# A change to a kernel

A Trainium2 kernel in raw Bass. Each change is traced through the code before it is run; then its result is given, and at the end why.

## The inputs

From the reference program:

~~~python
D_MODEL = 1024
BATCH = 1
SEQ = 512
DEPTH = 2
DEC_BATCH = 8
DEC_SEQ = 1
PAST_LEN = 2048
PAGE_SIZE = 128
N_A_LAYERS = DEPTH // 2
N_B_LAYERS = DEPTH - N_A_LAYERS
HEAD_DIM = 64
D_MEM = D_MODEL // 4
N_MEM_HEADS = D_MEM // HEAD_DIM
N_MEM_TOK = 256
D_RNN = D_MODEL - D_MEM
N_LRU_BLOCKS = D_RNN // HEAD_DIM
LRU_BLOCK = D_RNN // N_LRU_BLOCKS
CONV_W = 4
LRU_C = 8.0
N_HEADS = D_RNN // HEAD_DIM
N_KV_GROUPS = 4
HEADS_PER_GROUP = N_HEADS // N_KV_GROUPS
CMP_LEN = 32
CMP_STRIDE = 16
CMP_HID = 2 * HEAD_DIM
SEL_LEN = 64
N_SEL = 16
WINDOW = 512
N_BUCKETS = 32
MAX_DISTANCE = 1024
N_GROUPS = 4
EXPERTS_PER_GROUP = 8
N_EXPERTS = N_GROUPS * EXPERTS_PER_GROUP
D_EXPERT = 128
TOP_K_IN_GROUP = 2
ALPHA = (2 * DEPTH) ** 0.25
BETA = (8 * DEPTH) ** -0.25
Q_BLOCK = 128
LN_EPS = 1e-5
NEG = -1e30
FORCE = 1e9
SCALE = HEAD_DIM ** -0.5
D_IN_A = 2 * D_RNN + D_MEM
D_IN_B = N_HEADS * HEAD_DIM + 3 * N_HEADS + D_MEM
D_KV_SHARED = 3 * 2 * N_KV_GROUPS * HEAD_DIM
~~~

The reference program's inputs, by name, type and shape:

~~~text
x_prompt: float32 [1, 512, 1024]
x_sample: float32 [8, 1, 1024]
mem_prompt: float32 [1, 256, 1024]
cache_cmp_kv: float32 [160, 128, 2, 4, 64]
cache_slc_kv: float32 [160, 128, 2, 4, 64]
cache_win_kv: float32 [8, 512, 2, 4, 64]
cache_mem_kv: float32 [2, 8, 256, 2, 4, 64]
state_lru_h: float32 [1, 8, 768]
state_conv: float32 [1, 8, 3, 768]
page_table: int32 [8, 16]
w_in_a: float32 [1, 1024, 1792]
conv_w: float32 [1, 4, 768]
conv_b: float32 [1, 768]
w_rg: float32 [1, 12, 64, 64]
b_rg: float32 [1, 768]
w_ig: float32 [1, 12, 64, 64]
b_ig: float32 [1, 768]
lru_lambda: float32 [1, 768]
w_in_b: float32 [1, 1024, 1060]
w_kv_shared: float32 [1024, 1536]
cmp_pe: float32 [2, 32, 64]
cmp_w1: float32 [2, 2048, 128]
cmp_b1: float32 [2, 128]
cmp_w2: float32 [2, 128, 64]
rel_bias: float32 [32, 12]
w_mem_kv: float32 [2, 1024, 512]
w_out: float32 [2, 1024, 1024]
ln1_g: float32 [2, 1024]
ln1_b: float32 [2, 1024]
ln2_g: float32 [2, 1024]
ln2_b: float32 [2, 1024]
w_router_g: float32 [2, 1024, 4]
b_router_g: float32 [2, 4]
w_router_e: float32 [2, 1024, 32]
b_router_e: float32 [2, 32]
w_exp_gate: float32 [2, 32, 1024, 128]
w_exp_up: float32 [2, 32, 1024, 128]
w_exp_down: float32 [2, 32, 128, 1024]
~~~

## The kernel

This version passes the check below. Parts that the changes do not touch are left out, as marked.

~~~python
import math
from contextlib import ExitStack
import numpy as np
import concourse.bass as bass
from concourse import mybir
F32 = mybir.dt.float32
I32 = mybir.dt.int32
ALU = mybir.AluOpType
ACT = mybir.ActivationFunctionType
AX = mybir.AxisListType
P = 128
D = 1024
# ... lines 13 to 73 left out
def attention_duos():
    duos = [(0, qt, "mem", pair, 0) for qt in range(QT) for pair in range(2)]
    for qt in range(QT):
        duos += [(1, qt, "nsa", pair, hh) for pair in range(2) for hh in range(HPG)]
        duos += [(1, qt, "mem", pair, 0) for pair in range(2)]
    return duos
DUOS = attention_duos()
L_DUOS = [range(0, 8), range(8, len(DUOS))]
NSA_DUOS = [d for d in L_DUOS[1] if DUOS[d][2] == "nsa"]
# ... lines 83 to 86 left out
S_ORDER = [{"nsa": ["slc", "win", "cmp"], "mem": ["mem"]}, {"nsa": ["slc", "cmp", "win"], "mem": ["mem"]}]
E_ORDER = {"nsa": [("slc", 0), ("slc", 1), ("win", 0), ("win", 1), ("cmp", 0), ("cmp", 1)],
           "mem": [("mem", 0), ("mem", 1)]}
T_ORDER = {"nsa": [("slc", 0), ("slc", 1), ("win", 0), ("win", 1), ("cmp", 0)], "mem": [("mem", 0), ("mem", 1)]}
A_ORDER = {"nsa": ["slc", "win", "cmp"], "mem": ["mem"]}
DVE_SCALED = {"nsa": [("slc", 0), ("slc", 1), ("cmp", 0), ("cmp", 1)], "mem": [("mem", 0), ("mem", 1)]}
POOL_SCALED = {"nsa": [("win", 0), ("win", 1)], "mem": []}
B_ORDER = {"nsa": ["slc", "win"], "mem": ["mem"]}
# ... lines 95 to 108 left out
def build(nc, dr):
    ctx = ExitStack()
    with ctx:
# ... lines 112 to 180 left out
        KT_ = {"slc": ar(4160, 2, TOK), "win": ar(5200, 2, TOK)}
        VT_ = {"slc": ar(6240, 5, 256), "win": ar(7520, 5, 256)}
# ... lines 183 to 388 left out
        def duo_nk(d, br):
            layer, qt, kind, pair, hh = DUOS[d]
            return {"cmp": NCP, "mem": MEM}.get(br, (qt + 1) * P)
# ... lines 392 to 394 left out
        def duo_scores(d, br, half):
            layer, qt, kind, pair, hh = DUOS[d]
# ... lines 397 to 400 left out
            if br == "cmp":
                return q, kcT[r0:r0 + 64, pair, :]
            return q, KT_[br][r0:r0 + 64, pair, 0:duo_nk(d, br)]
        def duo_bank(d, br, half):
            if br == "cmp":
                return PS[:, 7, 32 * half:32 * half + NCP]
            return PS[:, {"win": 2}.get(br, 0) + half, 0:duo_nk(d, br)]
        def duo_probs(d, br, half):
            if DUOS[d][0] == 0:
                return P_MEM0[d % 3][:, half, :]
            if br == "cmp":
                return P_CMP[d % 3][:, half, 0:NCP]
            return P_ROWS[d % 3][:, 1 if br == "win" else 0, half, 0:duo_nk(d, br)]
        def duo_turned(d, br, half):
            if DUOS[d][0] == 0:
                return PT_MEM0[:, half, :]
            if br == "cmp":
                return PT_CMP[:, half, :]
            return PT_ROWS[:, 1 if br == "win" else 0, half, :]
        def duo_value(d, br, half, kt):
            layer, qt, kind, pair, hh = DUOS[d]
# ... lines 422 to 424 left out
            if br == "cmp":
                return vcp[0:NCP, a:a + 64]
            return VT_[br][:, kt, a:a + 64]
        def duo_head(d, half):
            layer, qt, kind, pair, hh = DUOS[d]
            return (2 * pair + half) * HPG + hh
        def duo_col(d, br, half):
            return half if br == "mem" else 3 * half + ("cmp", "slc", "win").index(br)
        def duo_out(d):
            return PS[:, 6, 0:128]
        def page_fill(eng, buf, kind, b, js, free, n, landed):
            rows = buf.rearrange("p (j x) -> p j x", j=PAGES)
            for at in range(0, len(js), 8):
# ... lines 438 to 440 left out
                for j, pg in zip(part, pgs):
                    eng.dma_start(rows[:, j], dr[kind][bass.ds(pg, 1)].rearrange("o p j -> (o p) j")).then_inc(landed, 16)
# ... lines 443 to 466 left out
        def _(sp):
# ... lines 468 to 493 left out
            def mem_fills(layer, ns=range(4)):
                for n in ns:
                    kind, b0 = "kkvv"[n], 4 * (n % 2)
                    f = 4 * layer + n
                    at_least(sp, kv_used, f - 1 if n >= 2 else 0)
                    sp.dma_start(mem_half[layer][f % 2], dr["mem" + kind][layer, b0:b0 + 4].rearrange("b p x -> p b x")
# ... lines 500 to 571 left out
        def _(pool):
# ... lines 573 to 654 left out
            for i, br in enumerate(("slc", "win")):
# ... lines 656 to 658 left out
            for i, d in enumerate(NSA_DUOS):
                pool.wait_ge(coefs_ready, i + 1)
                for half in range(2):
                    c, v = duo_col(d, "win", half), duo_probs(d, "win", half)
# ... lines 663 to 669 left out
        def _(pe):
# ... lines 671 to 789 left out
                f = 4 * layer
                pe.wait_ge(dm_pt, 1 + layer)
                for b in range(B):
                    if b % 4 == 0:
                        fill_landed(pe, f + 2 + b // 4)
                    for kt in range(2):
                        for pair in range(2):
                            n = b * 4 + pair * 2
                            mm = pe.matmul(PS[:, 7, 384 + n:384 + n + 2],
                                           mem_half[layer][b // 4][:, b % 4, kt * 256 + pair * P:kt * 256 + pair * P + P],
                                           PTM[layer][:, kt, n:n + 2], start=(n == 0 and kt == 0),
                                           stop=(b == 7 and kt == 1), skip_group_check=True)
                    if b % 4 == 3:
                        mm.then_inc(kv_used, 1)
            pe.wait_ge(bd_in, 16)
            pe.wait_ge(cmp_out, 16)
            for n in range(14):
                fm_unit(C_INA + n, X, both)
                if 2 <= n < 8:
                    gates_of(n - 2)
                if n == 9:
                    pe.wait_ge(gate_sig, 12)
                    sample_scores(0)
                if n == 10:
                    sample_turn(0)
                if n == 12:
                    sample_values(0)
            def duo_s(d, br, half):
                if d >= 1 and DUOS[d - 1][2] == "mem":
                    pe.wait_ge(exp_done, count_all(E_ORDER, d - 1))
                elif d >= 1:
                    held = {"mem": ("slc", half), "cmp": ("cmp", 1)}.get(br, (br, half))
                    pe.wait_ge(max_done, count_through(E_ORDER, d - 1, held))
                q, k = duo_scores(d, br, half)
                if br == "cmp" and half == 0:
                    pe.wait_ge(s_done[1], count_through(S_ORDER[1], d, "cmp"))
                pe.matmul(duo_bank(d, br, half), q, k, start=True, stop=True).then_inc(s_done[half], 1)
            def duo_t(d, br, half):
                if br == "win":
                    pe.wait_ge(win_scaled, count_through(POOL_SCALED, d, (br, half)))
                else:
                    pe.wait_ge(scaled, count_through(DVE_SCALED, d, (br, half)))
                if half == 0:
                    at_least(pe, pt_act, count_through(A_ORDER, d, br) - 1)
                else:
                    at_least(pe, pt_dve, count_through(B_ORDER, d, br) - 1)
                for i, (a, n) in enumerate(duo_tiles(d, br)):
                    mm = pe.transpose(PS[0:n, 4 + half, a:a + P], duo_probs(d, br, half)[:, a:a + n], ident[:])
                if br == "cmp":
                    pe.wait_ge(scaled, count_through(DVE_SCALED, d, ("cmp", 1)))
                    mm = pe.transpose(PS[0:NCP, 4, P:2 * P], duo_probs(d, br, 1), ident[:])
                mm.then_inc(pt_ready, 1)
            def duo_v(d, br, first=False, last=False):
                pe.wait_ge(pt_act, count_through(A_ORDER, d, br))
                if br != "cmp":
                    pe.wait_ge(pt_dve, count_through(B_ORDER, d, br))
                if first:
                    at_least(pe, o_moved, d)
                tiles = duo_tiles(d, br)
                for kt, (a, n) in enumerate(tiles):
                    for half in range(2):
                        r0 = 64 * half
                        mm = pe.matmul(duo_out(d)[r0:r0 + 64], duo_value(d, br, half, kt),
                                       duo_turned(d, br, half)[0:n, a:a + P], start=(first and kt == 0),
                                       stop=(last and kt == len(tiles) - 1))
                if last:
                    mm.then_inc(v_done, 1)
            def duo_step(d, ds, event):
                old, new = d - 2, d + 1
                olds = DUOS[old][2] if old in ds else None
                news = DUOS[new][2] if new in ds else None
                if olds:
                    br = "slc" if olds == "nsa" else "mem"
                    duo_t(old, br, 0)
                    if event:
                        at_least(pe, ev_done, sum(v < d for v in EVENT_DUO))
                    duo_t(old, br, 1)
                if news == "mem":
                    duo_s(new, "mem", 0)
                    duo_s(new, "mem", 1)
# ... lines 870 to 886 stand in the diff
                    duo_v(old, "cmp", last=True)
                if event and d in EVENT_DUO:
                    event(EVENT_DUO.index(d))
            def prompt_attention(layer, event=None):
                ds = L_DUOS[layer]
                for d in range(ds.start - 1, ds.stop + 2):
                    duo_step(d, ds, event)
            def norm(n):
                pe.wait_ge(*((acc_done, 2 * NRT * (n // 2 + 1)) if n % 2 else (lin_dve, KT * (n // 2 + 1))))
                for hf, (a, m) in enumerate(both):
                    for k in range(KT):
                        mm = pe.matmul(PS[:, 4 + hf, 0:m], onesD[:], R[:, k, a:a + m], start=(k == 0), stop=(k == 7))
                    mm.then_inc(mu_ready, 1)
                for hf, (a, m) in enumerate(both):
                    pe.wait_ge(sqr_ready, 2 * n + hf + 1)
                    for k in range(KT):
                        mm = pe.matmul(PS[:, 6 + hf, 0:m], onesD[:], MIX[:, k, a:a + m], start=(k == 0), stop=(k == 7))
                    mm.then_inc(var_ready, 1)
            def moe(layer):
                s0 = SUPERS * layer
                def weights(t, part):
                    home, landed, nth = pair_home(layer, t, part)
                    pe.wait_ge(landed, (16 if SEQ[t] < STATIC else 32) * nth)
                    return home
                def gate_up(t, part):
                    if part == 0:
                        at_least(pe, hid_done, s0 + t - 1)
                    w = weights(t, part)
                    for k in range(4):
                        for side in range(2):
                            r0 = SLOT * side
                            mm = pe.matmul(PS[r0:r0 + SLOT, t % 2, 0:2 * P], XT[t % 2][:, 4 * part + k, r0:r0 + SLOT],
                                           w[:, side, k * 256:k * 256 + 256],
                                           start=(part == 0 and k == 0), stop=(part == 1 and k == 3))
                            if k == 3:
                                mm.then_inc(mw_used, 1)
                def turn_hidden(t):
                    pe.wait_ge(hid_done, s0 + t + 1)
                    pe.transpose(PS[:, 2 + t % 2, 0:P], hidm[t % 2], ident[:]).then_inc(ht_ready, 1)
                def down(t):
                    w = weights(t, 2)
                    pe.wait_ge(ht_moved, s0 + t + 1)
                    at_least(pe, y_act, s0 + t)
                    at_least(pe, y_dve, s0 + t)
                    for h in range(2):
                        for side in range(2):
                            r0 = SLOT * side
                            mm = pe.matmul(PS[r0:r0 + SLOT, 6 + h, :], hidT[t % 2][:, r0:r0 + SLOT],
                                           w[:, side, h * 512:h * 512 + 512], start=True, stop=True)
                            if h == 1:
                                mm.then_inc(mw_used, 1)
                def turn_rows(t):
                    pe.wait_ge(xg_land[t % NXG], 16 * (len(range(t % NXG, SUPERS, NXG)) * layer + t // NXG + 1))
                    at_least(pe, xt_act, s0 + t)
                    at_least(pe, xt_dve, s0 + t)
                    for k in range(KT):
                        mm = pe.transpose(PS[:, 4 + k // 4, (k % 4) * P:(k % 4) * P + P],
                                          xg[t % NXG][:, k * P:k * P + P], ident[:])
                    mm.then_inc(xt_ready, 1)
                pe.wait_ge(x_ready, KT * (2 * layer + 1))
                for rt in range(NRT):
                    for k in range(KT):
                        mm = pe.matmul(PS[0:RT, 4, rt * 36:rt * 36 + 36], X[:, k, rt * RT:rt * RT + RT],
                                       wr[:, layer, k, :], start=(k == 0), stop=(k == KT - 1))
                mm.then_inc(lg_ready, 1)
                for n in range(2 * NRT + 1):
                    if n == 2 * NRT:
                        pe.wait_ge(rk_in, 16 * (1 + layer))
                        pe.wait_ge(og_ready, 1 + layer)
                        ranks = PS[:, 5, 0:EXPERTS * (NRT + 1)].rearrange("p (t e) -> p t e", e=EXPERTS)
                        ones = onesD[0:RT, :]
                        pe.matmul(ranks, ones, OEX[0:RT, 0:NRT + 1], start=True, stop=False)
                        for d in range(2, NRT + 1):
                            pe.matmul(ranks[:, d:], ones, OEX[0:RT, 1:NRT + 2 - d], start=False, stop=False)
                        pe.matmul(ranks, RK[0:RT, RK_UP:RK_UP + P], OEX[0:RT, 1:], start=False, stop=True
                                  ).then_inc(rank_ready, 1)
                        break
                    at_least(pe, xs_moved, 2 * NRT * layer + n - 3)
                    rt, h = divmod(n, 2)
                    for k in range(4):
# ... lines 967 to 1044 left out
            for u in range(21):
# ... lines 1046 to 1092 left out
                if u == 17:
# ... lines 1094 to 1096 left out
                    own_scores("win", 0)
# ... lines 1098 to 1111 left out
            def event(k):
# ... lines 1113 to 1138 left out
                elif what[0] == "recent":
# ... lines 1140 to 1142 left out
                    for s in range(2):
# ... lines 1144 to 1150 left out
                        mm = pe.matmul(PS[0:32, 5, 256 * s:256 * s + 256], OWNT[:, 128 + 32 * i:160 + 32 * i],
                                       VT_["win"][:, QT, :], start=False, stop=True)
# ... lines 1153 to 1177 left out
        def _(act):
# ... lines 1179 to 1257 left out
            def duo_turned_act(d, br):
                act.wait_ge(pt_ready, count_through(T_ORDER, d, (br, 0)))
                at_least(act, v_done, d)
                if br == "cmp":
# ... lines 1262 to 1265 left out
            def duo_move(d):
                layer, qt, kind, pair, hh = DUOS[d]
                act.wait_ge(v_done, d + 1)
                m = 6 + pair if kind == "mem" else pair * HPG + hh
                move(MIX[:, m, qt * P:qt * P + P], duo_out(d)).then_inc(o_moved, 1)
            def prompt_attention(layer, spread_factors=None):
                ds = L_DUOS[layer]
                for d in range(ds.start, ds.stop + 3):
                    kind = DUOS[d][2] if d in ds else None
# ... lines 1275 to 1277 left out
                    if kind:
                        duo_exp(d, *E_ORDER[kind][0])
# ... lines 1280 to 1283 left out
                    if kind:
                        duo_exp(d, *E_ORDER[kind][1])
                    if kind == "nsa":
                        duo_exp(d, "win", 0)
                    if olds == "nsa":
                        duo_turned_act(d - 2, "win")
                    if kind == "nsa":
                        duo_exp(d, "win", 1)
                        duo_exp(d, "cmp", 0)
                    if olds == "nsa":
                        duo_turned_act(d - 2, "cmp")
                    if kind == "nsa":
                        duo_exp(d, "cmp", 1)
# ... lines 1297 to 1344 left out
            for u in range(21):
# ... lines 1346 to 1360 left out
                else:
                    br, n = ("win", c - C_KVW) if c < C_KVS else ("slc", c - C_KVS)
# ... lines 1363 to 1407 left out
        def _(dve):
# ... lines 1409 to 1496 left out
                link(dve.memset(z, 0.0))
                for h2 in range(2):
                    r0 = 64 * h2
                    for pair in range(2):
                        v = z[r0:r0 + 64].rearrange("p (b x) -> p b x", x=68)
                        ins = dve.tensor_copy(v[:, :, pair * 34 + h2:pair * 34 + h2 + 1],
                                              q[r0:r0 + 64, pair, T:TOK].rearrange("p (b o) -> p b o", o=1))
                return ins
            def sample_max(layer):
                dve.wait_ge(kv_used, 4 * layer + 2)
                dve.tensor_reduce(st[0:MROWS, 0:1], PS[0:MROWS, 7, 0:MEM], AX.X, ALU.max, negate=True
                                  ).then_inc(dm_max, 1)
            def sample_probs(layer):
                L = LM[layer][0:MROWS]
                dve.wait_ge(dm_exp, 1 + layer)
                link(dve.reciprocal(st[0:MROWS, 2:3], st[0:MROWS, 1:2]))
                dve.tensor_scalar(L, L, st[0:MROWS, 2:3], None, ALU.mult).then_inc(dm_p, 1)
            def sample_turned(layer):
                dve.wait_ge(dm_t, 1 + layer)
                dve.tensor_copy(PTM[layer], PS[:, 7, MEM:MEM + 64].rearrange("p (t x) -> p t x", t=2)
                                ).then_inc(dm_pt, 1)
            def sample_out(layer):
                dve.wait_ge(kv_used, 4 * layer + 4)
                for h2 in range(2):
                    r0 = 64 * h2
                    v = PS[r0:r0 + 64, 7, 384:384 + MROWS].rearrange("p (b a x) -> p a b x", a=2, x=2)
                    ins = dve.tensor_copy(MIX[r0:r0 + 64, 6:8, T:TOK], v[:, :, :, h2])
                ins.then_inc(dm_out, 1)
            def duo_max(d, br, half):
                layer, qt, kind, pair, hh = DUOS[d]
                if br == "mem":
                    if half == 0:
                        dve.wait_ge(s_done[0], count_through(S_ORDER[0], d, br))
                        dve.wait_ge(s_done[1], count_through(S_ORDER[1], d, br))
                        dve.tensor_reduce(jst[:, d % 4, 0, 0:2], PS[:, 0:2, 0:MEM], AX.X, ALU.max, negate=True
                                          ).then_inc(max_done, 2)
                    return
                dve.wait_ge(s_done[half], count_through(S_ORDER[half], d, br))
                if br == "cmp" and half == 1:
                    dve.wait_ge(s_done[0], count_through(S_ORDER[0], d, br))
                if d - 3 >= L_DUOS[layer].start:
                    if DUOS[d - 3][2] == "mem":
                        dve.wait_ge(pt_ready, count_all(T_ORDER, d - 3))
                    else:
                        dve.wait_ge(pt_ready, count_through(T_ORDER, d - 3, (br, 0 if br == "cmp" else half)))
                nk, h, c = duo_nk(d, br), duo_head(d, half), duo_col(d, br, half)
                bias = cmpB[:, 8 * (QT - 1 - qt):8 * (QT - 1 - qt) + NCP, h] if br == "cmp" else TH[:, h, T - nk:T]
                dve.tensor_tensor_reduce(out=duo_probs(d, br, half), in0=duo_bank(d, br, half), in1=bias, scale=1.0,
                                         scalar=3.0e38, op0=ALU.add, op1=ALU.min, accum_out=jst[:, d % 4, 0, c:c + 1]
                                         ).then_inc(max_done, 1)
            def duo_coef(d):
                layer, qt, kind, pair, hh = DUOS[d]
                dve.wait_ge(exp_done, count_all(E_ORDER, d))
                if kind == "mem":
                    link(dve.reciprocal(jst[:, d % 4, 2, 0:2], jst[:, d % 4, 1, 0:2]))
                    return
                link(dve.reciprocal(jst[:, d % 4, 1, :], jst[:, d % 4, 1, :]))
                h = duo_head(d, 0)
                coef = jst[:, d % 4, 2, :].rearrange("p (a b) -> p a b", a=2)
                if qt == 0:
                    link(dve.tensor_scalar(jst[:, d % 4, 1, 0:6:3], jst[:, d % 4, 1, 0:6:3], pcol("valid", 0), None,
                                           ALU.mult))
                dve.tensor_tensor(coef, jst[:, d % 4, 1, :].rearrange("p (a b) -> p a b", a=2),
                                  spread(gates[:, qt, 3 * h:3 * h + 3], 0, 9, 2), ALU.mult).then_inc(coefs_ready, 1)
                dve.wait_ge(coefs_ready, NSA_DUOS.index(d) + 1)
            def duo_scale(d, br, half):
                c = duo_col(d, br, half)
                v = duo_probs(d, br, half)
                dve.tensor_scalar(v, v, jst[:, d % 4, 2, c:c + 1], None, ALU.mult).then_inc(scaled, 1)
            def duo_turned_dve(d, br):
                dve.wait_ge(pt_ready, count_through(T_ORDER, d, (br, 1)))
                at_least(dve, v_done, d)
                nk = duo_nk(d, br)
                dve.tensor_copy(duo_turned(d, br, 1)[:, 0:nk], PS[:, 5, 0:nk]).then_inc(pt_dve, 1)
            def prompt_attention(layer, event=None):
                ds = L_DUOS[layer]
                for d in range(ds.start, ds.stop + 2):
                    kind = DUOS[d][2] if d in ds else None
                    mids = DUOS[d - 1][2] if d - 1 in ds else None
                    olds = DUOS[d - 2][2] if d - 2 in ds else None
# ... lines 1577 to 1582 stand in the diff
                    if mids:
                        duo_coef(d - 1)
                        duo_scale(d - 1, *E_ORDER[mids][0])
                        duo_scale(d - 1, *E_ORDER[mids][1])
                    if placed:
# ... lines 1588 to 1599 stand in the diff
                    if mids == "nsa":
                        duo_scale(d - 1, "cmp", 0)
                        duo_scale(d - 1, "cmp", 1)
            def out_units(c0):
                for m in range(KT):
                    dve.wait_ge(w_used, c0 + m + 1)
                    bank = lin_bank(c0 + m)
                    dve.scalar_tensor_tensor(out=halves(R[:, m, :]), in0=halves(X[:, m, :]), scalar=ALPHA,
                                             in1=PS[:, bank:bank + 2, 0:HALF], op0=ALU.mult, op1=ALU.add
                                             ).then_inc(lin_dve, 1)
            def norm(n):
                for hf, (a, m) in enumerate(both):
                    dve.wait_ge(mu_ready, 2 * n + hf + 1)
                    dve.tensor_tensor(R[:, :, a:a + m], R[:, :, a:a + m], bcast(PS[:, 4 + hf, 0:m], 0, KT),
                                      ALU.subtract).then_inc(xm_ready, 1)
                for hf, (a, m) in enumerate(both):
                    dve.wait_ge(var_ready, 2 * n + hf + 1)
                    dve.tensor_scalar(rs[:, a:a + m], PS[:, 6 + hf, 0:m], EPS, None, ALU.add).then_inc(ve_ready, 1)
                dve.wait_ge(xm_ready, 2 * n + 2)
                for hf, (a, m) in enumerate(both):
                    dve.wait_ge(std_ready, 2 * n + hf + 1)
                    link(dve.reciprocal(rs[:, a:a + m], rs[:, a:a + m]))
                    dve.tensor_tensor(R[:, :, a:a + m], R[:, :, a:a + m], bcast(rs[:, a:a + m], 0, KT),
                                      ALU.mult).then_inc(nrm_ready, 1)
            def router(layer):
                rampg = bcast(rowc[0:RT, 2 * NSB:2 * NSB + EGRP], 0, NRT)
                ramp8 = bcast(rowc[0:RT, 2 * NSB + EGRP:ROWC], 0, NRT)
                dve.wait_ge(lg_ready, 1 + layer)
                lg = LG[0:RT]
                sc = [SC[0:RT, i, :] for i in range(12)]
                og, tg, le, o1, o2, t8 = OG[0:RT], TG[0:RT], LE[0:RT], O1[0:RT], O2[0:RT], T8[0:RT]
                link(dve.tensor_tensor(lg, PS[0:RT, 4, 0:NRT * 36].rearrange("p (t x) -> p t x", t=NRT),
                                       bcast(rb[0:RT, layer, :], 0, NRT), ALU.add))
                def top(vals, width, ramp, onehot, tmp, mx, mr):
                    link(dve.tensor_reduce(mx, vals, AX.X, ALU.max))
                    link(dve.tensor_tensor(tmp, vals, bcast(mx, 1, width), ALU.is_equal))
                    link(dve.tensor_tensor(tmp, tmp, ramp, ALU.mult))
                    link(dve.tensor_reduce(mr, tmp, AX.X, ALU.max))
                    link(dve.tensor_tensor(onehot, tmp, bcast(mr, 1, width), ALU.is_equal))
                top(lg[:, :, 0:EGRP], EGRP, rampg, og, tg, sc[0], sc[1])
                dve.memset(OEX[0:RT, 0], 0.0)
                dve.memset(OEX[0:RT, NRT + 1], 0.0)
                dve.tensor_tensor(tg, lg[:, :, 0:EGRP], bcast(sc[0], 1, EGRP), ALU.subtract)
                lex = lg[:, :, EGRP:36].rearrange("p t (g e) -> p t g e", g=EGRP)
                m1 = M1[0:RT]
                link(dve.tensor_tensor(m1, lex, bcast(og, 2, EPG), ALU.mult))
                link(dve.tensor_reduce(le, m1.rearrange("p t g e -> p t e g"), AX.X, ALU.add))
                top(le, EPG, ramp8, o1, t8, sc[2], sc[1])
                link(dve.scalar_tensor_tensor(out=le, in0=o1, scalar=NEG, in1=le, op0=ALU.mult, op1=ALU.add))
                top(le, EPG, ramp8, o2, t8, sc[5], sc[1])
                o12 = O12[0:RT]
                for i, o in enumerate((o1, o2)):
                    ins = dve.tensor_tensor(o12[:, i].rearrange("p t (g e) -> p t g e", g=EGRP), bcast(og, 2, EPG),
                                            bcast(o, 1, EGRP), ALU.mult)
                link(ins)
                dve.tensor_tensor(OEX[0:RT, 1:NRT + 1], o12[:, 0], o12[:, 1], ALU.add).then_inc(og_ready, 1)
                dve.tensor_tensor(sc[3], sc[5], sc[2], ALU.subtract).then_inc(rmax_ready, 1)
                dve.wait_ge(rk_in, 16 * (1 + layer))
                val = RK[0:RT, RK_VAL:RK_VAL + 6 * NRT].rearrange("p (i v) -> p i v", v=3)
                dve.wait_ge(rexp_ready, 1 + layer)
                link(dve.tensor_reduce(sc[6], tg, AX.X, ALU.add))
                link(dve.tensor_scalar(sc[8], sc[4], 1.0, None, ALU.add))
                link(dve.tensor_tensor(sc[7], sc[6], sc[8], ALU.mult))
                link(dve.reciprocal(val[:, 0:NRT, 0], sc[7]))
                link(dve.tensor_tensor(val[:, NRT:, 0], val[:, 0:NRT, 0], sc[4], ALU.mult))
                dve.wait_ge(rank_ready, 1 + layer)
                cnt, nov, cum, delta = [CNT[:, i, :] for i in range(4)]
                ranks = PS[0:RT, 5, 0:EXPERTS * NRT].rearrange("p (t e) -> p t e", e=EXPERTS)
                link(dve.tensor_scalar(cnt, PS[:, 5, EXPERTS * NRT:EXPERTS * (NRT + 1)], float(D), None, ALU.mult))
                link(dve.tensor_tensor(N8, bcast(cnt, 1, 8), bcast(RK[:, RK_TH:RK_TH + 8], 0, EXPERTS), ALU.is_gt))
                link(dve.tensor_reduce(nov, N8, AX.X, ALU.add))
                link(dve.tensor_tensor_scan(cum, RK[:, RK_ONE:RK_ONE + EXPERTS], nov, 0.0, ALU.mult, ALU.add))
                link(dve.tensor_tensor(delta, cum, nov, ALU.subtract))
                link(dve.scalar_tensor_tensor(out=delta, in0=delta, scalar=float(SLOT),
                                              in1=RK[:, RK_DC:RK_DC + EXPERTS], op0=ALU.mult, op1=ALU.add))
                sm = SM[0:RT]
                link(dve.scalar_tensor_tensor(out=sm, in0=ranks, scalar=float(SLOT) / D, in1=bcast(delta[0:RT], 0, NRT),
                                              op0=ALU.is_ge, op1=ALU.mult))
                link(dve.scalar_tensor_tensor(out=sm, in0=ranks, scalar=float(D), in1=sm, op0=ALU.mult, op1=ALU.add))
                link(dve.tensor_tensor(sm, sm, bcast(RK[0:RT, RK_E64:RK_E64 + EXPERTS], 0, NRT), ALU.add))
                p12, sl = P12[0:RT], SL[0:RT]
                link(dve.tensor_tensor(p12, bcast(sm, 0, 2), o12, ALU.mult))
                link(dve.tensor_reduce(sl[:, 0, :].rearrange("p (k t) -> p k t", k=2), p12, AX.X, ALU.add))
# ... lines 1683 to 1796 left out
            for br in ("slc", "win"):
# ... lines 1798 to 1960 left out
def kernel(**inputs):
# ... lines 1962 to 2077 left out
    dr = {k: nc.dram_tensor(k, list(v.shape), mybir.dt.from_np(v.dtype), kind="ExternalInput").ap()
          for k, v in dram.items()}
    dr.update({k: nc.dram_tensor(k, s, F32, kind="ExternalOutput").ap() for k, s in outs.items()})
    dr.update({k: nc.dram_tensor(k, s, F32, kind="Internal").ap() for k, s in scratch.items()})
# ... lines 2082 to 2097 left out
    slc, win = rows
# ... lines 2099 to 2101 left out
    s_win = np.concatenate([o["o_winold"].reshape(B, T - 1, 2, GRP, HD), win[T:, None]], axis=1)
    s_conv = np.concatenate([state[:, 1:], xr[3:, None]], axis=1)
    leaves = (y[None, :T], y[T:, None], cmp_[None, :T], slc[None, :T], win[None, :T], mem, h[None, :1],
              xr[None, None, :3], cmp_[T:, None], slc[T:, None], s_win, h[None, 1:], s_conv[None])
    return tuple(f(a) for a in leaves)
~~~

## The check

Each version is built for the chip and then run in the instruction-level simulator with its race detector on. The run must end, and the outputs must be finite and agree with the reference within bounds. A version can fail by a data race, a semaphore race, a deadlock, NaN or inf, wrong values, a read of memory that it has not written, or a refusal by the build. The simulator fills memory that was never written with NaN and refuses most reads of bytes that still belong to an earlier tile.

## Change 1, to the kernel above

~~~diff
--- before.py
+++ after.py
@@ -870,17 +870,16 @@
                 elif news:
                     duo_s(new, "slc", 0)
                     duo_s(new, "slc", 1)
+                    duo_s(new, "win", 0)
+                    duo_s(new, "cmp", 1)
+                    duo_s(new, "win", 1)
+                    duo_s(new, "cmp", 0)
                 if olds == "nsa":
                     duo_t(old, "win", 0)
                     duo_t(old, "win", 1)
                     duo_v(old, "slc", first=True)
                 elif olds:
                     duo_v(old, "mem", first=True, last=True)
-                if news == "nsa":
-                    duo_s(new, "win", 0)
-                    duo_s(new, "cmp", 1)
-                    duo_s(new, "win", 1)
-                    duo_s(new, "cmp", 0)
                 if olds == "nsa":
                     duo_t(old, "cmp", 0)
                     duo_v(old, "win")
@@ -1577,6 +1576,9 @@
                     if kind:
                         duo_max(d, *E_ORDER[kind][0])
                         duo_max(d, *E_ORDER[kind][1])
+                    if kind == "nsa":
+                        duo_max(d, "win", 0)
+                        duo_max(d, "win", 1)
                     placed = event and d - 1 in EVENT_DUO
                     if olds and not placed:
                         duo_turned_dve(d - 2, B_ORDER[olds][0])
@@ -1588,12 +1590,8 @@
                         event(EVENT_DUO.index(d - 1))
                     if olds and placed:
                         duo_turned_dve(d - 2, B_ORDER[olds][0])
-                    if kind == "nsa":
-                        duo_max(d, "win", 0)
                     if olds == "nsa":
                         duo_turned_dve(d - 2, "win")
-                    if kind == "nsa":
-                        duo_max(d, "win", 1)
                     if kind == "nsa":
                         duo_max(d, "cmp", 0)
                         duo_max(d, "cmp", 1)
~~~

### Trace

1. The diff, hunk by hunk.
- PE hunk: the four `duo_s(new, ...)` calls for win 0, cmp 1, win 1 and cmp 0 move ahead of `duo_t(old, "win", *)` and `duo_v(old, "slc"/"mem")`. This touches banks 2, 3 and 7, `max_done`, `exp_done` and `s_done`.
- DVE hunk 1: `duo_max(d, "win", 0/1)` moves ahead of `duo_turned_dve(d-2, first branch)`, `duo_coef`, `duo_scale` and `event`. This touches banks 2 and 3, `P_ROWS[d%3]`, `jst`, `s_done`, `pt_ready` and `max_done`.
- DVE hunk 2 removes the old positions of those two calls.

2. Increment order per semaphore. `s_done[0]` still runs slc, win, cmp and `s_done[1]` runs slc, cmp, win, matching S_ORDER. `max_done` still runs slc0, slc1, win0, win1, cmp0, cmp1, matching E_ORDER. `pt_ready`, `pt_dve` and `scaled` keep their order. All counts remain valid. No operand, shape or space changes.

3. New PE step d (old = d-2, new = d+1): T(d-2,slc0), event wait, T(d-2,slc1), S(d+1: slc0, slc1, win0, cmp1, win1, cmp0), T(d-2,win0), T(d-2,win1), V(d-2,slc), T cmp, V win, V cmp, event.
New DVE iteration d: max(d: slc0, slc1, win0, win1), turned(d-2,slc), coef and scale(d-1), turned(d-2,win), max(d: cmp0, cmp1), scale cmp(d-1).

4. Waits of the moved score matmuls. For an nsa predecessor, `held = {"mem": ("slc", half), "cmp": ("cmp", 1)}.get(br, (br, half))`, so S(d+1,cmp,1) runs `pe.wait_ge(max_done, count_through(E_ORDER, d, ("cmp", 1)))`. It needs DVE's max(d,cmp,1), which comes at the end of DVE iteration d. S(d+1,win,h) needs max(d,win,h), now early in iteration d.

5. What stands before max(d,cmp,1) on DVE? `if olds == "nsa": duo_turned_dve(d - 2, "win")`, whose first line is `dve.wait_ge(pt_ready, count_through(T_ORDER, d, (br, 1)))`. It needs the increment from `duo_t(old, "win", 1)` in PE step d. In the passing order that transpose came before S(d+1,cmp,1). It now comes after. Question: is there a d with d-2, d and d+1 all nsa?

6. Layout. SEQ 512 and P 128 give QT = 4, consistent with 8 layer-0 duos. HPG = 12/4 = 3. Each qt has 6 nsa duos and 2 mem duos: nsa 8 to 13, mem 14 and 15, nsa 16 to 21, and so on to 39. Layer 0 (duos 0 to 7) is all mem. There `news == "mem"` takes the unchanged branch and `kind == "nsa"` is false, so nothing changes. `count_through` is among the lines left out; it is read by its name as the cumulative count through that item.

7. Step 7: no old, new = 8. All six S(8) wait on `exp_done` for duo 7, which is satisfied from layer 0. Step 8: no old, new = 9. S(9,cmp,1) needs max(8,cmp,1). DVE iteration 8 has no olds and its maxes' own waits need only S(8), which has been issued. Step 9: old = 7 is not in `ds`, new = 10. S(10,cmp,1) needs max(9,cmp,1). DVE iteration 9 has no olds, and coef(8) needs `exp_done` through duo 8 (8·2 + 6 = 22) from ACT iteration 8, which needs only max(8). These three steps can complete.

8. Step 10: old = 8, new = 11. T(8,slc0) and T(8,slc1) raise `pt_ready` from 16 to 18. S(11,slc0), S(11,slc1) and S(11,win0) need `max_done` of 29, 30 and 31 (16 + 12 + 1, 2, 3). DVE iteration 10 supplies these first; d-3 = 7 < 8, so no `pt_ready` wait applies. S(11,cmp,1) then waits for `max_done` ≥ 16 + 18 = 34. DVE reaches 32 after max(10,win1), then runs turned(8,slc) (`pt_ready` ≥ 18, met), coef(9) and the scales. It then waits in turned(8,win) for `pt_ready` ≥ 16 + 4 = 20.

9. `pt_ready` stands at 18. Values 19 and 20 come only from `mm.then_inc(pt_ready, 1)` in T(8,win0) and T(8,win1), which lie behind PE's wait for 34. Values 33 and 34 of `max_done` come only from max(10,cmp,*), which lies behind DVE's wait for 20. Each engine holds at a wait in its own stream that only the other can release. The cycle does not depend on timing or on `placed`.

10. Could a race come earlier? Bank 7 cmp slices: S(new,cmp,1) is guarded by the `max_done` wait, and S(cmp,0) by the `s_done[1]` wait. Banks 2 and 3 are guarded by max(d,win,h). The early max(d,win) writes `P_ROWS[d%3]` under its `pt_ready` wait on duo d-3 (none where d-3 < 8), which is unchanged, and its `jst` column in slot d%4 has no earlier layer-1 reader before d = 12. In steps 7 to 9 there is no old, so PE's order equals the passing order. The `event` bodies are largely left out. S(9) and S(10) stay after them in order, because events close the previous step. On DVE, max win now precedes the event, and it touches only duo buffers.

11. Weighing. The cycle at PE step 10 and DVE iteration 10 forms on every schedule, in layer 1's prompt attention. No earlier fault is shown by the printed lines. The forecast is a deadlock: PE waiting for `max_done` 34, DVE waiting for `pt_ready` 20.

Verdict before the run: it deadlocks (chance of passing: 2 in 100).

### Result

The version deadlocked.

~~~text
DeadlockException: Deadlock detected!
simulate(): machine quiescent with 25 timeline(s) still parked — deadlock:
  core 0 I-12318: parked on SemWait { wait: SyncWait { sync_type: semaphore, id: 162, ant_name: Some("pt_ready"), wait_mode: sem_ge_imm, wait_value: Some(19), wait_reg: None }, receive_overhead_ns: 4 }
  core 0 I-14216: parked on SemWait { wait: SyncWait { sync_type: semaphore, id: 162, ant_name: Some("pt_ready"), wait_mode: sem_ge_imm, wait_value: Some(20), wait_reg: None }, receive_overhead_ns: 11 }
  core 0 I-15875: parked on SemWait { wait: SyncWait { sync_type: semaphore, id: 178, ant_name: Some("sv_used"), wait_mode: sem_ge_imm, wait_value: Some(1), wait_reg: None }, receive_overhead_ns: 0 }
  core 0 I-4875: parked on SemWait { wait: SyncWait { sync_type: semaphore, id: 160, ant_name: Some("coefs_ready"), wait_mode: sem_ge_imm, wait_value: Some(3), wait_reg: None }, receive_overhead_ns: 35 }
[cut]
~~~

## Trying a fix

Step 9 found this cycle. The `pt_ready` 20 wait is DVE's `duo_turned_dve(8, "win")`; 19 matches ACT's wait for win 0, and `coefs_ready` 3 awaits duo 10. A repair can free `max_done` 34 from `pt_ready` 20; taking the cmp maxes first keeps every hoist.

~~~diff
--- before.py
+++ after.py
@@ -1591,9 +1591,9 @@
                     if olds and placed:
                         duo_turned_dve(d - 2, B_ORDER[olds][0])
-                    if olds == "nsa":
-                        duo_turned_dve(d - 2, "win")
                     if kind == "nsa":
                         duo_max(d, "cmp", 0)
                         duo_max(d, "cmp", 1)
+                    if olds == "nsa":
+                        duo_turned_dve(d - 2, "win")
                     if mids == "nsa":
                         duo_scale(d - 1, "cmp", 0)
~~~

The cmp maxes of duo d need only its scores and the cmp transposes of duo d-3, both issued by PE step d-1. They precede the win turn, so PE gets `max_done` 34 and then raises `pt_ready` to 20. Orders within `max_done` and `pt_dve` stay, and the cmp maxes still follow the event. The risk is a left-out event body that relied on the old order, perhaps over bank 7; a pass is likely. Chance of passing: 85 in 100.

The patched version passed the check.

The run confirms that moving the cmp maxes ahead of `duo_turned_dve(d - 2, "win")` ends the deadlock and that no second fault shows in the simulator; the patched version was not run on a chip. The patch cures the cycle and keeps every moved call. It gives up the old place of the win turned copy, which now queues behind both cmp maxes. The risk named for `event` bodies was a guess at left-out lines. The try named only the cmp transposes of duo d-3; where duo d-3 is mem, the cmp maxes wait for its mem transposes instead, which PE step d-1 also issues.

## Why change 1 failed

The rule comes from the code: each engine runs its stream in order and blocks at its own wait, so two waits whose increments each stand behind the other never end. Before the change, both `duo_t(old, "win", ...)` calls stood ahead of `duo_s(new, "cmp", 1)` on PE, which protected these lines. A chip would hang too (not run): the Trainium skill, Debugging Trainium Hangs, lists unsatisfiable semaphore waits as a cause of hangs.

The trace in hindsight. Steps 5, 8 and 9 decided it, and they hold: step 5 found the reversed order, step 8 counted it at d = 10, step 9 closed the cycle. The `max_done` value 34 is not in the printed part of the message. Step 6 read `count_through` by name; the message's `pt_ready` values support that reading. Steps 7 and 10 rested partly on left-out ACT and `event` lines; the failing run reported no earlier fault, and the patched version, which keeps the moved scores and win maxes, passed.

To carry over. When a raw Bass change moves a waiting instruction earlier in one engine's stream, find the incrementing line on the other engine and list every wait in front of it. If one of those waits needs, directly or through the waits of further engines, an instruction that now stands behind the moved one, the streams deadlock. Start with the first trip in which all the stages concerned are active.
